# A change to a kernel

A Trainium2 kernel in raw Bass. Each change is traced through the code before it is run; then its result is given, and at the end why.

## The inputs

From the reference program:

~~~python
D_MODEL = 1024
BATCH = 1
SEQ = 2048
DEPTH = 1
HEAD_DIM = 64
ATTN_WIDTH = D_MODEL // 2
N_HEADS = ATTN_WIDTH // HEAD_DIM
N_KV_HEADS = 2
KV_GROUP = N_HEADS // N_KV_HEADS
KV_WIDTH = N_KV_HEADS * HEAD_DIM
WINDOW = 128
ATTN_BLOCK = 128
ROPE_THETA = 10000.0
NEG_INF = -1e30
LRU_WIDTH = D_MODEL - ATTN_WIDTH
LRU_BLOCKS = 8
LRU_BLOCK_DIM = LRU_WIDTH // LRU_BLOCKS
CONV_WIDTH = 4
LRU_C = 8.0
MIX_WIDTH = ATTN_WIDTH + LRU_WIDTH
IN_WIDTH = ATTN_WIDTH + 2 * KV_WIDTH + 2 * LRU_WIDTH
N_EXPERTS = 64
TOP_K = 8
N_GROUPS = 8
TOPK_GROUPS = 4
D_EXPERT = D_MODEL // 4
ROUTED_SCALE = 2.5
MOE_BLOCK = 128
ALPHA = (2.0 * DEPTH) ** 0.25
BETA = (8.0 * DEPTH) ** -0.25
NORM_EPS = 1e-5
kernel_name = "hymba_swa_rglru_moe_deepnorm"
_drawn_inputs = setup_inputs
def setup_inputs(seed: int = 0) -> dict:
    key = jax.random.key(seed)
    ks = jax.random.split(key, 32)
    L = DEPTH
    f32 = jnp.float32
    def nrm(k, shape, scale):
        return jax.random.normal(k, shape, f32) * scale
    u = jax.random.uniform(ks[8], (L, LRU_WIDTH), f32, minval=0.9, maxval=0.999)
    s = u ** (1.0 / LRU_C)
    lam = jnp.log(s) - jnp.log1p(-s)
    return {
        "x": nrm(ks[0], (BATCH, SEQ, D_MODEL), 1.0),
        "w_in": nrm(ks[1], (L, D_MODEL, IN_WIDTH), D_MODEL ** -0.5),
        "conv_w": nrm(ks[2], (L, CONV_WIDTH, LRU_WIDTH), CONV_WIDTH ** -0.5),
        "conv_b": nrm(ks[3], (L, LRU_WIDTH), 0.02),
        "w_rg": nrm(ks[4], (L, LRU_BLOCKS, LRU_BLOCK_DIM, LRU_BLOCK_DIM), LRU_BLOCK_DIM ** -0.5),
        "b_rg": nrm(ks[5], (L, LRU_WIDTH), 0.02),
        "w_ig": nrm(ks[6], (L, LRU_BLOCKS, LRU_BLOCK_DIM, LRU_BLOCK_DIM), LRU_BLOCK_DIM ** -0.5),
        "b_ig": nrm(ks[7], (L, LRU_WIDTH), 0.02),
        "lam": lam,
        "sinks": nrm(ks[9], (L, N_HEADS), 0.5),
        "g_attn": 1.0 + nrm(ks[10], (L, ATTN_WIDTH), 0.02),
        "g_lru": 1.0 + nrm(ks[11], (L, LRU_WIDTH), 0.02),
        "w_out": nrm(ks[12], (L, MIX_WIDTH, D_MODEL), MIX_WIDTH ** -0.5 * BETA),
        "ln1_g": 1.0 + nrm(ks[13], (L, D_MODEL), 0.02),
        "ln1_b": nrm(ks[14], (L, D_MODEL), 0.02),
        "w_router": nrm(ks[15], (L, D_MODEL, N_EXPERTS), D_MODEL ** -0.5),
        "e_bias": nrm(ks[16], (L, N_EXPERTS), 0.01),
        "w_gate": nrm(ks[17], (L, N_EXPERTS, D_MODEL, D_EXPERT), D_MODEL ** -0.5),
        "w_up": nrm(ks[18], (L, N_EXPERTS, D_MODEL, D_EXPERT), D_MODEL ** -0.5),
        "w_down": nrm(ks[19], (L, N_EXPERTS, D_EXPERT, D_MODEL), D_EXPERT ** -0.5 * BETA),
        "ws_gate": nrm(ks[20], (L, D_MODEL, D_EXPERT), D_MODEL ** -0.5),
        "ws_up": nrm(ks[21], (L, D_MODEL, D_EXPERT), D_MODEL ** -0.5),
        "ws_down": nrm(ks[22], (L, D_EXPERT, D_MODEL), D_EXPERT ** -0.5 * BETA),
        "ln2_g": 1.0 + nrm(ks[23], (L, D_MODEL), 0.02),
        "ln2_b": nrm(ks[24], (L, D_MODEL), 0.02),
    }
def setup_inputs(seed=0):
    import zlib
    import numpy as np
    out = dict(_drawn_inputs(seed))
    spreads = {}
    factors = {'b_rg': 4.924, 'b_ig': 4.215, 'sinks': 4.88, 'ln2_g': 2.912, 'ln2_b': 2.849}
    for name, (base, spread) in spreads.items():
        noise = np.random.default_rng([zlib.crc32(name.encode()), seed]).standard_normal(out[name].shape)
        drawn = base * np.exp(spread * noise) if base else spread * noise
        out[name] = __import__('jax').numpy.asarray(drawn.astype(out[name].dtype))
    for name, factor in factors.items():
        out[name] = (out[name] * factor).astype(out[name].dtype)
    return out
~~~

## The kernel

This version passes the check below. Parts that the changes do not touch are left out, as marked.

~~~python
from contextlib import ExitStack
import numpy as np
import concourse.bass as bass
from concourse import mybir
P = 128
D = 1024
SEQ = 2048
TILES = SEQ // P
KC = D // P
HD = 64
HEADS = 8
KVH = 2
ATT = 512
LRU = 512
LC = LRU // P
TAPS = 4
IN_W = 1792
Q_COL, KV_COL, XR_COL, YG_COL = 0, 512, 768, 1280
GROUP = 4
GT = GROUP * P
GROUPS = TILES // GROUP
EXPERTS = 64
TOP_K = 8
EGROUPS = 8
EG_SIZE = EXPERTS // EGROUPS
TOPK_GROUPS = 4
FE = 256
# ... lines 28 to 30 left out
QUADS = 4
QP = P // QUADS
FEATS = D // QUADS
PIECE = ROW_W // QUADS
WIDE = PIECE + EXPERTS // QUADS
ROWS = SEQ + P
ALPHA = 2.0 ** 0.25
EPS = 1e-5
NEG = -1e30
LRU_C = 8.0
W_SLOTS = 2
# ... lines 42 to 47 stand in the diff
WORDS = BLOCKS + AHEAD
NEXT_BIT, RANK_BIT, FIRST_BIT = 6, 12, 19
F = mybir.dt.float32
FR = mybir.dt.float32r
I32 = mybir.dt.int32
U32 = mybir.dt.uint32
ALU = mybir.AluOpType
ACT = mybir.ActivationFunctionType
AX = mybir.AxisListType
def carry_wait(eng, passed):
    eng.sem_inc(passed, 1)
# ... lines 59 to 75 left out
def bcast(ap, axis, n):
    pairs = [list(x) for x in ap.ap]
    pairs.insert(axis, [0, n])
    return bass.AP(tensor=ap.tensor, offset=ap.offset, ap=pairs)
def wo_view(raw_gu):
    return raw_gu[:].rearrange("p s k n -> p (s k n)").rearrange("p (k n) -> p k n", n=D)
def mixed_view(raw_d, n):
    return raw_d[:, 0, n, :].rearrange("p (k n) -> p k n", k=KC)
def mixer(nc, x, w_in, conv_w, conv_b, w_rg, b_rg, w_ig, b_ig, lam, sinks, g_attn, g_lru,
          ident, ident_h, cos_h, sin_h, mask_h, maskf_h, split_d, mixed, ssa, ssl,
          w_out, raw_gu, raw_d, wo_hi, wo_lo, shared, early):
    wo_in, wohi_s, wolo_s, mixed_in = early
    spent = []
    with ExitStack() as ctx:
        def sb(name, shape, dt=F):
            return ctx.enter_context(nc.sbuf_tensor(name, shape, dt))
        def sem(name):
            spent.append(nc.alloc_semaphore(name=name))
# ... lines 94 to 106 left out
        rows = sb("rows", [(TAPS + 5) * LC, P])
# ... lines 108 to 111 left out
        sp = sb("sp", [P, 8, LC])
# ... lines 113 to 122 left out
        V = sb("V", [P, GROUP + 1, P])
# ... lines 124 to 127 left out
        mx, nm, ds, es, den, dtot, rden = (small[:, i, :] for i in range(7))
# ... lines 129 to 229 left out
        def _(sp_):
# ... lines 231 to 247 left out
            def load_wo(q):
                dst = wo_view(raw_gu)[:, 2 * q:2 * q + 2, :]
                if q >= 2:
                    sp_.dma_start(dst, w_out[0, 2 * q * P:(2 * q + 2) * P, :].rearrange("(k p) n -> p k n", p=P)).then_inc(wo_in[q], 16)
                    return
                for j in range(KVH):
                    rows = w_out[0, j * ATT // KVH:(j + 1) * ATT // KVH, :].rearrange("(c d) n -> d c n", d=HD)
                    sp_.dma_start(dst[j * HD:(j + 1) * HD], rows[:, 2 * q:2 * q + 2, :]).then_inc(wo_in[q], 16)
# ... lines 256 to 319 left out
            for n in range(2):
                sp_.dma_start(mixed_view(raw_d, n), mixed[n]).then_inc(mixed_in[n], 16)
# ... lines 322 to 365 left out
        def _(act):
            with nc.allow_non_contiguous_dma("small constants"):
                act.dma_start(lamc, lam[0].rearrange("(c p) -> p c", p=P)).then_inc(ident_lam_in, 16)
                act.dma_start(rows[0:TAPS * LC, :], conv_w[0].rearrange("k (c p) -> (k c) p", p=P)).then_inc(rows_in, 16)
                for i, v in ((0, conv_b), (1, b_rg), (2, b_ig), (4, g_lru)):
                    at = (TAPS + i) * LC
                    act.dma_start(rows[at:at + LC, :], v[0].rearrange("(c p) -> c p", p=P)).then_inc(rows_in, 16)
                at = (TAPS + 3) * LC
# ... lines 374 to 560 left out
        def _(dve):
            def low_x(t, g):
                u = T["x", t, g]
                dve.wait_ge(xhi_s, GROUP * g + t + 1)
                at = slice(t * P, (t + 1) * P)
# ... lines 566 to 628 left out
            def gate(c, g):
# ... lines 630 to 635 left out
            def rope_part(part, i):
# ... lines 637 to 647 left out
                last = nc.vector.tensor_tensor(r1[:, :, 1, :], v[:, :, 0, :], s1, ALU.mult)
                if part:
                    if i % GROUP == GROUP - 1:
                        nc.vector.tensor_copy(V[:, 0, :], u.tile[:, P:2 * P])
                    last = nc.vector.tensor_copy(V[:, i % GROUP + 1, :], u.tile[:, P:2 * P])
# ... lines 653 to 969 left out
class Step:
    def __init__(self, turn, k):
        self.n, self.turn, self.slot = turn * 2 + k, turn + k // 2, k % 2
    def next(self):
        return Step(self.turn, 1) if self.slot == 0 else Step(self.turn, 2)
    def wait(self, eng, sem, behind=0, per=1, of=None):
        eng.wait_ge(sem, (self.n + 1 - behind) * per + ((of - per) if of else 0))
# ... lines 977 to 979 left out
    def wait_slot(self, eng, sems, behind=0, per=1):
# ... lines 981 to 983 left out
def two_deep(eng, steps, head, tail):
# ... lines 985 to 997 left out
    last = steps // 2 - 1
# ... lines 999 to 1001 left out
def loads_ahead(eng, steps, load, store, last_store=None):
# ... lines 1003 to 1007 left out
    turn = steps // 2 - 2
# ... lines 1009 to 1011 left out
def output_and_route(nc, passed, x, w_out, ln1_g, ln1_b, w_router, e_bias, ident, before_h, mixed, ssa, ssl,
# ... lines 1013 to 1015 left out
    HALF = KC // 2
    used_up = []
    routes = [(t, 2) for t in range(0, TILES, 2)]
    with ExitStack() as ctx:
        def sb(name, shape, dt=F):
            return ctx.enter_context(nc.sbuf_tensor(name, shape, dt))
        def ps(name, shape):
            return ctx.enter_context(nc.psum_tensor(name, shape, F))
        def sem(name):
            used_up.append(nc.alloc_semaphore(name=name))
# ... lines 1026 to 1028 left out
        before = sb("before", [P, EGROUPS, EGROUPS])
# ... lines 1030 to 1223 left out
        def _(dve):
# ... lines 1225 to 1266 left out
            def group_scores(r):
# ... lines 1268 to 1272 left out
                for i in range(w):
                    at = slice(i * EGROUPS, (i + 1) * EGROUPS)
                    last = nc.vector.tensor_tensor(sel[:, at, :, :], bcast(s[:, at, :], 2, 2), bcast(b, 2, 2), ALU.add)
# ... lines 1276 to 1290 left out
            def allowed(r):
# ... lines 1292 to 1297 left out
                for i in range(w):
                    last = nc.vector.max(top[:, i, :], msel[:, i, :])
                link(last)
                for i in range(w):
                    last = nc.vector.match_replace(out=rep[:, i, :], in_to_replace=top[:, i, :], in_values=msel[:, i, :],
# ... lines 1303 to 1361 left out
        def _(pe):
# ... lines 1363 to 1380 left out
            def first_tile():
                pe.wait_ge(mhi_s, 1)
                for part, (left, right) in enumerate(passes):
                    for k in range(KC):
                        acc, k0 = (psA, 0) if k < HALF else (psL, HALF)
# ... lines 1386 to 1395 left out
            def turn(n):
# ... lines 1397 to 1438 left out
def gather_rows(nc, htab, to, at, done):
    nc.gpsimd.indirect_dma_start(out=to[:], out_offset=None, in_=htab,
                                 in_offset=bass.IndirectOffsetOnAxis(ap=at[:, 0:1], axis=0)).then_inc(done, 16)
def gather_pieces(nc, hcut, to, at, done):
    for g in range(QUADS):
        nc.gpsimd.indirect_dma_start(out=to[:, g, 0:PIECE], out_offset=None, in_=hcut.rearrange("r a w -> (r a) w"),
                                     in_offset=bass.IndirectOffsetOnAxis(ap=at[:, g:g + 1], axis=0)).then_inc(done, 16)
def place_and_share(nc, ident, consts, place_in, mask, cum, dpf, dbf, table, n_turns, idx, pidx, tails_s, xg, gi, gi_s, x_in,
# ... lines 1447 to 1449 left out
    hT, hT_hi, hT_lo, away, split, guhi_s, gulo_s, loaded = first_weights
# ... lines 1451 to 1453 left out
    with ExitStack() as ctx:
        def sb(name, shape, dt=F):
            return ctx.enter_context(nc.sbuf_tensor(name, shape, dt))
        def ps(name, shape):
            return ctx.enter_context(nc.psum_tensor(name, shape, F))
        def sem(name):
            return ctx.enter_context(nc.semaphore(name))
# ... lines 1461 to 1488 left out
        be = sb("be", [P, 4, 2])
# ... lines 1490 to 1525 left out
        y_s = sem("y4_s")
# ... lines 1527 to 1543 left out
        def _(sp):
# ... lines 1545 to 1554 left out
            def store(n):
                sp.wait_ge(out_s, n + 1)
                sp.dma_start(acc[n * P:(n + 1) * P, :], out[n % 2][:]).then_inc(acc_out[n % 2], 16)
# ... lines 1558 to 1566 left out
            sp.dma_start(acc[SEQ:ROWS, :], zeros[:]).then_inc(pads_out, 16)
# ... lines 1568 to 1604 left out
        def _(act):
# ... lines 1606 to 1616 left out
            def high_HT(n):
                act.wait_ge(HTps_s, n + 1)
                if n:
                    act.wait_ge(y_s, n)
                nc.scalar.activation(HT_hi[:], psH[:, 0:FE].rearrange("p (a b) -> p a b", a=2), ACT.Copy).then_inc(HThi_s, 1)
            def places(n):
                if compared(n):
                    act.wait_ge(away_s, n // 3 + 1)
                else:
# ... lines 1626 to 1630 left out
                    for k in range(TOP_K):
                        last = nc.scalar.activation(away[n % 2][:, k, :], iota[:, 0:P], ACT.Abs, scale=-1.0, bias=dpf[:, n, k:k + 1])
                    last.then_inc(abs_s, 1)
# ... lines 1634 to 1645 left out
            for raw, hi, lo in d_pieces:
                nc.scalar.activation(hi, raw, ACT.Copy).then_inc(shared_hi_s, 1)
            for n in range(EARLY):
                if n + 1 < EARLY:
                    silu(n + 1)
                high_HT(n)
                if n + 3 < EARLY:
                    high(n + 3)
# ... lines 1654 to 1661 stand in the diff
                for t in dispatched(n):
                    places(t)
                if n == EARLY - 3:
                    for t in dispatched(n + 1):
                        places(t)
        @block.vector
        def _(dve):
            done = [0]
# ... lines 1670 to 1685 left out
            def finish(n):
                dve.wait_ge(y_s, n + 1)
# ... lines 1688 to 1704 left out
            def positions():
# ... lines 1706 to 1709 left out
                for n in range(TILES):
                    last = nc.vector.max(d8[:, n, :], dm[:, n, :])
                link(last)
# ... lines 1713 to 1727 left out
            def indices():
# ... lines 1729 to 1736 left out
                for a in range(QUADS):
                    for g in range(QUADS):
                        last = nc.vector.tensor_scalar(pidx[a * QP:(a + 1) * QP, :, g], odd[g * QP:(g + 1) * QP], float(QUADS), float(a),
                                                       ALU.mult, ALU.add)
                last.then_inc(idx_s, 1)
# ... lines 1742 to 1757 left out
            def codes():
# ... lines 1759 to 1761 left out
                at = be[:, 0, :]
# ... lines 1763 to 1826 left out
        def _(pe):
            pe.wait_ge(cast_s, 3)
            nc.tensor.matmul(psC[:, 0:EXPERTS], ones[:], cumb[:, TILES, :], start=True, stop=True).then_inc(count_s, 1)
            def row_ranks():
                pe.wait_ge(tri_s, 1)
                for hf in range(2):
                    t8 = slice(hf * 8, hf * 8 + 8)
# ... lines 1834 to 1867 left out
            def down(n):
# ... lines 1869 to 1874 left out
                for hf in range(2):
                    for part, (left, right) in enumerate(((HT_hi, 0), (HT_hi, 1), (HT_lo, 0))):
# ... lines 1877 to 1881 left out
                m.then_inc(y_s, 1)
# ... lines 1883 to 1889 left out
            down(0)
            for n in range(1, EARLY):
                turn_H(n)
                if n + 2 < EARLY:
                    gate_up(n + 2, (0,))
                    down(n)
                    gate_up(n + 2, (1, 2))
                for t in dispatched(n):
                    dispatch(t)
                if n == EARLY - 2:
                    nc.tensor.matmul(psD[:, 0:BLOCKS], zr[:, 0:P], zr[:], start=False, stop=True, skip_group_check=True).then_inc(disp_s, 1)
# ... lines 1901 to 1910 stand in the diff
        def sb(name, shape, dt=F):
            return ctx.enter_context(nc.sbuf_tensor(name, shape, dt))
        def ps(name, shape):
            return ctx.enter_context(nc.psum_tensor(name, shape, F))
        def sem(name):
            return ctx.enter_context(nc.semaphore(name))
        HALF = KC // 2
        gu_hi, gu_lo = gu[:, :, 0], gu[:, :, 1]
# ... lines 1919 to 1935 left out
        gate_in, up_in, down_in = loaded
        si_s = sem("si_s")
# ... lines 1938 to 1955 left out
        y_s = [sem(f"y5_s{i}") for i in range(2)]
        block = ctx.enter_context(nc.Block())
        def load(eng, ap, high):
            _, v = nc.values_load_multi_w_load_instructions(
                ap, engines=[eng.engine], min_val=0, max_val=high,
                skip_runtime_bounds_check_because="the tables hold block counts and expert numbers clamped on the chip")
# ... lines 1962 to 1964 left out
        class Entry:
            def __init__(self, word):
                self.word = word
            def expert(self):
# ... lines 1969 to 1976 left out
            def slot(self):
# ... lines 1978 to 1980 left out
        def entries(eng, first, n):
            ap = table[0:1, first:first + n] if isinstance(first, int) else table[0:1, bass.ds(first, n)]
            return [Entry(v) for v in load(eng, ap, (1 << FIRST_BIT + 1) - 1)]
        GU_SPLITS = 2
        def parts(raw, slot):
            def piece(t, at, k):
                return t[:, bass.ds(at, 1) if not isinstance(at, int) else slice(at, at + 1), k, :].rearrange("p a k n -> p (a k) n")
            for t, hi, lo, k in ((wgu, gu_hi, gu_lo, slice(0, HALF)), (wgu, gu_hi, gu_lo, slice(HALF, KC)),
                                 (wd, d_hi, d_lo, slice(0, FE // P))):
                yield piece(t, raw, k), piece(hi, slot, k), piece(lo, slot, k)
        def when_first(eng, entry, body):
            with eng.If(entry.first() > 0):
                body()
            with eng.Else():
                eng.sem_inc(passed, 1)
        def steps(i):
            for n in range(TURN):
                s = Step(i * (TURN // 2) + n // 2, n % 2)
                yield n, s, n % 2
        def turns(eng, body):
            nt = eng.value_load(n_turns[0:1, 0:1], min_val=0, max_val=BLOCKS // TURN)
            with eng.Fori(0, BLOCKS // TURN // BUNCH) as j:
                with eng.If(j * BUNCH < nt):
                    with eng.Fori(0, BUNCH // 2) as q:
                        for side in range(2):
# ... lines 2006 to 2008 left out
                            with eng.Else():
                                eng.sem_inc(passed, 1)
                with eng.Else():
                    eng.sem_inc(passed, 1)
            return nt
        @block.sync
        def _(sp):
            with sp.Fori(0, EXPERTS // W_SLOTS - 1) as i:
# ... lines 2017 to 2022 stand in the diff
                            sp.wait_ge(dlo_s, before)
# ... lines 2024 to 2033 stand in the diff
                carry_wait(sp, passed)
# ... lines 2035 to 2042 stand in the diff
                pool.wait_ge(acc_out[k], 16 * EARLY // 2)
            nc.gpsimd.memset(xg[1][1][:, :, PIECE:WIDE], 0.0).then_inc(tails_s, 1)
            for side in range(2):
                to = 1 - side
                if side:
                    pool.wait_ge(turned[1], 1)
                    pool.wait_ge(pairw_s[0], 1)
                nc.gpsimd.tensor_copy(gi[0][to][:], idx[:, 2 + 2 * side:3 + 2 * side]).then_inc(gi_s, 1)
                pool.wait_ge(gi_s, 3 + 2 * side)
                gather_rows(nc, htab, xg[0][to], gi[0][to], x_in[0][to])
                if side:
                    pool.wait_ge(odd_turned, 1)
                nc.gpsimd.tensor_copy(gi[1][to][:], pidx[:, 1 + side, :]).then_inc(gi_s, 1)
                pool.wait_ge(gi_s, 4 + 2 * side)
# ... lines 2057 to 2062 stand in the diff
                    carry_wait(pool, passed)
                    to = 1 - side
                    if k:
# ... lines 2066 to 2078 stand in the diff
                    pool.wait_ge(x_in[k][side], ((nt + AHEAD // TURN + 1 - side) >> 1) * 16 * (QUADS if k else 1))
            carry_wait(pool, passed)
        @block.scalar
        def _(act):
            def high_x(nth, slot):
                if slot:
                    act.wait_ge(odd_turned, nth)
                    nc.scalar.activation(xT_hi[1][:], xF[:, 0:KC, :], ACT.Copy).then_inc(odd_xhi, 1)
# ... lines 2087 to 2090 left out
            def gather_index(s, k, to):
                act.wait_ge((turned[1], odd_turned)[k], s.turn + 2)
                carry_wait(act, passed)
                if k:
                    nc.scalar.activation(gi[1][to][:], pidx[:, bass.ds(s.turn + AHEAD // 2, 1), :].rearrange("p a g -> p (a g)"),
                                         ACT.Copy).then_inc(next_gi_s, 1)
                else:
                    nc.scalar.activation(gi[0][to][:], idx[:, bass.ds(s.n + AHEAD, 1)], ACT.Copy).then_inc(next_gi_s, 1)
            def scatter_index(s, k):
                act.wait_ge(added[k], s.turn * 16)
                carry_wait(act, passed)
                nc.scalar.activation(si[k][:], idx[:, bass.ds(s.n, 1)], ACT.Copy).then_inc(si_s, 1)
            def high(src, dst, done):
# ... lines 2104 to 2123 stand in the diff
                    high(src, hi, dhi_s)
            def silu(nth, slot, products):
                act.wait_ge(gu_s, nth)
                if products is not None:
                    act.wait_ge(H_s, products)
                nc.scalar.activation(sg[:], psG[slot][:, 0:FE], ACT.Silu).then_inc(silu_s, 1)
            high(*pieces[2][0:2], dhi_s)
            when_first(act, block0, lambda: split_gate_up(block0, None))
# ... lines 2132 to 2135 left out
            def body(i, side, pair):
                nexts = entries(act, i * TURN + 1, TURN + 1)
                for n, s, k in steps(i):
                    s.wait(act, HTps_s)
                    nc.scalar.activation(HT_hi[:], psH[:, 0:FE].rearrange("p (a b) -> p a b", a=2), ACT.Copy).then_inc(HThi_s, 1)
                    high_x(s.turn + 2, k)
# ... lines 2142 to 2144 left out
                    s.wait(act, yps_s[0])
                    scatter_index(s, k)
                    nc.scalar.activation(y[k][:, 0:512], psY[:, 0, :], ACT.Copy).then_inc(y_s[0], 1)
# ... lines 2148 to 2150 left out
        def _(dve):
            def turn_x(nth, side, landed):
# ... lines 2153 to 2156 left out
                carry_wait(dve, passed)
# ... lines 2158 to 2161 left out
            def low_x(nth, slot):
                if slot:
# ... lines 2164 to 2166 left out
                for h in range(2):
                    dve.wait_ge(xhi_s[h], nth)
                    at = slice(h * HALF, (h + 1) * HALF)
                    nc.vector.tensor_tensor(xT_lo[0][:, at, :], psX[h][:], xT_hi[0][:, at, :], ALU.subtract).then_inc(xlo_s[h], 1)
            def low(n, src, hi, dst):
                nc.vector.tensor_tensor(dst, src, hi, ALU.subtract).then_inc(dlo_s if n == 2 else gulo_s, 1)
            block0, block1 = entries(dve, 0, 2)
            pieces = list(parts(0, 1))
            def split_first(n):
                dve.wait_ge(*((dhi_s, 1) if n == 2 else (guhi_s, n + 1)))
                carry_wait(dve, passed)
                low(n, *pieces[n])
            def split(entry, n):
                raw = within(entry.next() & 1, 0, 1)
                src, hi, lo = list(parts(raw, 1 - entry.slot()))[n]
# ... lines 2182 to 2185 left out
                carry_wait(dve, passed)
                low(n, src, hi, lo)
            def pair_weight(entry, nth, slot, side=None):
                if slot:
                    dve.wait_ge(odd_wturn, nth)
                    carry_wait(dve, passed)
                    nc.vector.tensor_copy(pairw[1][:], psW[:, bass.ds(entry.column(), 1)]).then_inc(pairw_s[1], 1)
                    return
                dve.wait_ge(x_in[0][side], nth * 16)
                carry_wait(dve, passed)
                nc.vector.tensor_copy(pairw[0][:], xg[0][side][:, bass.ds(entry.expert() + D, 1)]).then_inc(pairw_s[0], 1)
            def product(nth, slot, weighed):
                dve.wait_ge(silu_s, nth)
                dve.wait_ge(pairw_s[slot], weighed)
# ... lines 2200 to 2218 left out
            def body(i, side, pair):
                nexts = entries(dve, i * TURN + 1, TURN + 1)
                for n, s, k in steps(i):
                    s.wait(dve, HThi_s)
# ... lines 2223 to 2225 left out
                    s.wait(dve, H_s)
# ... lines 2227 to 2233 left out
                    s.wait(dve, yps_s[1])
                    dve.wait_ge(added[k], s.turn * 16)
                    nc.vector.tensor_copy(y[k][:, 512:], psY[:, 1, :]).then_inc(y_s[1], 1)
# ... lines 2237 to 2240 left out
        def _(pe):
            def turn_x(nth, side, landed):
                pe.wait_ge(x_in[0][side], landed * 16)
                carry_wait(pe, passed)
                rows = xg[0][side][:, 0:D].rearrange("p (q c) -> p c q", c=KC)
# ... lines 2246 to 2251 left out
            def turn_weights(nth):
# ... lines 2253 to 2255 left out
                carry_wait(pe, passed)
                nc.tensor.transpose(psW[:], xF[:, KC, :], ident[:]).then_inc(odd_wturn, 1)
            def gate_up_high(nth, slot, entry, seen):
# ... lines 2259 to 2267 left out
                carry_wait(pe, passed)
# ... lines 2269 to 2273 left out
            def gate_up_low(nth, slot, entry, seen):
# ... lines 2275 to 2280 left out
                carry_wait(pe, passed)
# ... lines 2282 to 2299 left out
            def body(i, side, pair):
                words = entries(pe, i * TURN, TURN + 2)
                for n, s, k in steps(i):
                    w, r = words[n].slot(), words[n].rank()
                    gate_up_low(s.n + 2, 1 - k, words[n + 1], s.turn + 1 + k)
                    for h in range(2):
                        s.wait(pe, y_s[h], behind=1)
                    pe.wait_ge(dlo_s, r)
                    carry_wait(pe, passed)
                    s.wait(pe, HThi_s)
                    carry_wait(pe, passed)
                    for h in range(2):
                        for part, (left, right) in enumerate(((HT_hi, d_hi), (HT_hi, d_lo), (HT_lo, d_hi))):
                            if h == 0 and part == 2:
                                s.wait(pe, HTlo_s)
                                carry_wait(pe, passed)
# ... lines 2316 to 2323 left out
                    carry_wait(pe, passed)
# ... lines 2325 to 2334 left out
def share_and_norm(nc, passed, ident, ln2_g, ln2_b, hT_d, acc, out, raw_gu, raw_d, shared_in, hT_in, n_turns, added):
    LATE = TILES - EARLY
    with ExitStack() as ctx:
        def sb(name, shape, dt=F):
            return ctx.enter_context(nc.sbuf_tensor(name, shape, dt))
        def ps(name, shape):
            return ctx.enter_context(nc.psum_tensor(name, shape, F))
        def sem(name):
            return ctx.enter_context(nc.semaphore(name))
# ... lines 2344 to 2385 left out
        y_s = sem("y6_s")
# ... lines 2387 to 2417 left out
        def _(sp):
            def load_z(t):
                sp.dma_start(z[:, t, :], acc[t * P:(t + 1) * P, :]).then_inc(z_in[t], 16)
# ... lines 2421 to 2430 left out
            for k in range(2):
                sp.wait_ge(added[k], nt * (16 * TURN // 2))
                carry_wait(sp, passed)
# ... lines 2434 to 2445 left out
        def _(pool):
# ... lines 2447 to 2456 left out
            def at(t):
                return slice(t, t + 1)
            def factors(t):
                link(nc.gpsimd.tensor_tensor(rstd[:, at(t)], ve[:, at(t)], nhalf[:], ALU.pow))
                nc.gpsimd.tensor_tensor(nmr[:, at(t)], nmean[:, at(t)], rstd[:, at(t)], ALU.mult).then_inc(factor_s, 1)
# ... lines 2462 to 2466 left out
            def mean(t):
                pool.wait_ge(total_s, other.index(t) + 1)
                nc.gpsimd.tensor_scalar(nmean[:, at(t)], total[:, at(t)], -1.0 / D, None, ALU.mult).then_inc(nmean_s, 1)
# ... lines 2470 to 2474 left out
            def last_factor(t):
                pool.wait_ge(stat_s, 3 * own.index(t) + 3)
                link(nc.gpsimd.tensor_scalar(ve[:, at(t)], mv[:, t, 1:2], EPS, None, ALU.add))
                nc.gpsimd.tensor_tensor(rstd[:, at(t)], ve[:, at(t)], nhalf[:], ALU.pow).then_inc(last_s, 1)
# ... lines 2479 to 2494 left out
        def _(act):
# ... lines 2496 to 2507 left out
            def high_HT(n):
                j = n - EARLY
                act.wait_ge(HTps_s, j + 1)
                if j:
                    act.wait_ge(y_s, j)
# ... lines 2513 to 2554 left out
        def _(dve):
# ... lines 2556 to 2573 left out
            def add_shared(n):
                dve.wait_ge(y_s, n - EARLY + 1)
# ... lines 2576 to 2635 left out
        def _(pe):
# ... lines 2637 to 2664 left out
            def down(n):
# ... lines 2666 to 2671 left out
                for hf in range(2):
                    for part, (left, right) in enumerate(((HT_hi, 0), (HT_hi, 1), (HT_lo, 0))):
# ... lines 2674 to 2678 left out
                m.then_inc(y_s, 1)
# ... lines 2680 to 2682 left out
            for n in range(EARLY, TILES):
# ... lines 2684 to 2686 left out
                down(n)
                if n + 2 < TILES:
                    gate_up(n + 2, (1, 2))
def decoder_layer(nc, x, w_in, conv_w, conv_b, w_rg, b_rg, w_ig, b_ig, lam, sinks, g_attn, g_lru, w_out,
                  ln1_g, ln1_b, w_router, e_bias, w_gate, w_up, w_down, ws_gate, ws_up, ws_down, ln2_g, ln2_b,
# ... lines 2692 to 2697 left out
    acc = nc.dram_tensor("acc", [ROWS, D], F).ap()
    with ExitStack() as ctx:
        def sb(name, shape, dt=F):
            return ctx.enter_context(nc.sbuf_tensor(name, shape, dt))
# ... lines 2702 to 2707 left out
        passed = ctx.enter_context(nc.semaphore("passed"))
        with ExitStack() as under:
            def sbu(name, shape, dt, side):
                return under.enter_context(nc.sbuf_tensor(name, shape, dt, side=side))
# ... lines 2712 to 2721 left out
        raw_gu = sb("raw_gu", [P, W_SLOTS, KC, 2 * FE])
        raw_d = sb("raw_d", [P, W_SLOTS, FE // P, D])
        early = ([ctx.enter_context(nc.semaphore(f"wo_in{i}")) for i in range(KC // 2)],
                 ctx.enter_context(nc.semaphore("wohi_s")), ctx.enter_context(nc.semaphore("wolo_s")),
                 [ctx.enter_context(nc.semaphore(f"mixed_in{i}")) for i in range(2)])
        out_weights = ExitStack()
        out_weights.enter_context(nc.sbuf_tensor("gap_wo", [P, 96], F, side="right"))
        wo_hi, wo_lo = (out_weights.enter_context(nc.sbuf_tensor(n, [P, KC, D], FR, side="right")) for n in ("wo_hi", "wo_lo"))
        spent = mixer(nc, x, w_in, conv_w, conv_b, w_rg, b_rg, w_ig, b_ig, lam, sinks, g_attn, g_lru,
              ident, ident_h, cos_h, sin_h, mask_h, maskf_h, split_d, mixed, ssa, ssl,
              w_out, raw_gu, raw_d, wo_hi, wo_lo, shared, early)
        loaded = [ctx.enter_context(nc.semaphore(n)) for n in ("gate_in", "up_in", "down_in")]
        shared_in = ctx.enter_context(nc.semaphore("shared_in"))
        hT_in = [ctx.enter_context(nc.semaphore(f"hT6_in{i}")) for i in range(HT_AHEAD)]
        kept_out = [ctx.enter_context(nc.semaphore(f"kept_out{i}")) for i in range(2)]
        added = [ctx.enter_context(nc.semaphore(f"added{i}")) for i in range(2)]
        row_out = [ctx.enter_context(nc.semaphore(f"row_out{i}")) for i in range(2)]
        hT_out = [ctx.enter_context(nc.semaphore(f"hT_out{i}")) for i in range(2)]
        wt_out = [ctx.enter_context(nc.semaphore(f"wt_out{i}")) for i in range(2)]
        shared_hi_s = ctx.enter_context(nc.semaphore("ahead_hi_s"))
        shared_lo_s = ctx.enter_context(nc.semaphore("ahead_lo_s"))
        first_in = [ctx.enter_context(nc.semaphore(f"first_in{i}")) for i in range(2)]
        shared_gu_s = ctx.enter_context(nc.semaphore("shared_gu_s"))
        def prefetch_shared(eng):
            load_expert(eng, *(w.unsqueeze(1) for w in (ws_gate, ws_up, ws_down)), 0, 1, raw_gu, raw_d, [shared_in] * 3)
        def prefetch_shared_again(eng):
            load_expert(eng, *(w.unsqueeze(1) for w in (ws_gate, ws_up, ws_down)), 0, 0, raw_gu, raw_d, [shared_in] * 3)
        def prefetch_hT(eng):
# ... lines 2750 to 2760 stand in the diff
            def sbr(name, shape):
                return routing.enter_context(nc.sbuf_tensor(name, shape, F))
            s_hi = routing.enter_context(nc.sbuf_tensor("s_hi", [P, KC, 2 * FE], FR))
            mask = sbr("mask", [P, TILES, EXPERTS])
            cum = sbr("cum", [P, TILES + 1, EXPERTS])
            dpf = sbr("dpf", [P, TILES, TOP_K])
            dbf = sbr("dbf", [P, TILES, TOP_K])
            consts = (sbr("trif", [P, P]), sbr("iota", [P, BLOCKS]), sbr("token", [P, 2 * TILES]), sbr("blockno", [P, 2]))
            psG0 = routing.enter_context(nc.psum_tensor("psG0", [P, 2 * FE], F))
            psO = routing.enter_context(nc.psum_tensor("psO", [P, 2, 512], F))
            ahead = (s_hi, raw_gu_lo[:, 1], [psG0[:], psO[:, 0, :]], psO, shared_in, shared_hi_s, shared_lo_s, first_in, shared_gu_s)
# ... lines 2772 to 2778 left out
            spent = output_and_route(nc, passed, x, w_out, ln1_g, ln1_b, w_router, e_bias, ident, before_h, mixed,
                             ssa[:], ssl[:], htab, hcut, hT_d, mask, cum, raw_gu, raw_d, wo_hi, wo_lo, early, prefetch_shared,
                             row_out, hT_out, wt_out, acc, kept_out, spent, ahead, load_consts)
            out_weights.close()
            xg = [[gathered.enter_context(nc.sbuf_tensor(f"xg{i}", shape, F, side="right"))]
                  for i, shape in enumerate(([P, ROW_W], [P, QUADS, WIDE]))]
            gi = [[gathered.enter_context(nc.sbuf_tensor(f"gi{i}_{p}", [P, n], I32, side="right")) for p in range(2)]
                  for i, n in enumerate((1, QUADS))]
            pidx = gathered.enter_context(nc.sbuf_tensor("pidx", [P, WORDS // 2, QUADS], I32, side="right"))
            gathered.enter_context(nc.sbuf_tensor("gap_gu", [P, 112], F, side="right"))
            tails_s = gathered.enter_context(nc.semaphore("tails_s"))
            gi_s = gathered.enter_context(nc.semaphore("gi_s"))
            x_in = [[gathered.enter_context(nc.semaphore(f"xg_in{i}_{p}")) for p in range(2)] for i in range(2)]
# ... lines 2792 to 2799 left out
            first_split.enter_context(nc.sbuf_tensor("held_half", [P, 2, KC, 2 * FE], FR, side="right"))
            guhi_s = gathered.enter_context(nc.semaphore("guhi_s"))
            gulo_s = gathered.enter_context(nc.semaphore("gulo_s"))
            acc_out = [gathered.enter_context(nc.semaphore(f"acc_out{i}")) for i in range(2)]
            place_and_share(nc, ident, consts, place_in, mask, cum, dpf, dbf, table, n_turns, idx, pidx, tails_s, xg, gi, gi_s, x_in,
                            shared_in, raw_gu, raw_d, htab, hcut, hT_d, acc, prefetch_first, prefetch_second, row_out, hT_out, wt_out, kept_out, acc_out, spent, ahead,
                            (hT4, hT4_hi, hT4_lo, away4, gu[:, 1], guhi_s, gulo_s, loaded))
        first_split.close()
        gathered.enter_context(nc.sbuf_tensor("held_whole", [P, 2, 2, KC, 2 * FE], FR, side="right"))
        y = [sb(f"y5_{i}", [P, D]) for i in range(2)]
        si = [sb(f"si{i}", [P, 1], I32) for i in range(2)]
        experts(nc, passed, w_gate, w_up, w_down, ident, htab, hcut, acc, table, n_turns, idx, pidx, tails_s, xg, gi, gi_s, x_in, acc_out, gu, guhi_s, gulo_s, raw_gu, raw_d,
                loaded, y, si, added,
                prefetch_shared_again, prefetch_hT)
        gathered.close()
        share_and_norm(nc, passed, ident, ln2_g, ln2_b, hT_d, acc, out, raw_gu, raw_d, shared_in, hT_in, n_turns, added)
# ... lines 2816 to 2839 left out
def kernel(**inputs):
# ... lines 2841 to 2847 left out
    for name in _INS + list(consts):
        a = _np.ascontiguousarray(inputs[name] if name in inputs else consts[name])
        arrays[f"in_{name}_dram"] = a
        args.append(nc.dram_tensor(f"in_{name}_dram", a.shape, _mybir.dt.from_np(a.dtype), kind="ExternalInput").ap())
    for i, (shape, dtype) in enumerate(_OUTS):
        dt = _mybir.dt.from_np(_np.dtype(dtype))
        args.append(nc.dram_tensor(f"out_{i}_dram", shape, dt, kind="ExternalOutput").ap())
# ... lines 2855 to 2858 left out
~~~

## The check

Each version is built for the chip and then run in the instruction-level simulator with its race detector on. The run must end, and the outputs must be finite and agree with the reference within bounds. A version can fail by a data race, a semaphore race, a deadlock, NaN or inf, wrong values, a read of memory that it has not written, or a refusal by the build. The simulator fills memory that was never written with NaN and refuses most reads of bytes that still belong to an earlier tile.

## Change 1, to the kernel above

~~~diff
--- before.py
+++ after.py
@@ -42,6 +42,7 @@
 AHEAD = 6
 EARLY = 8
 HT_AHEAD = 6
+GU_PARTS, D_PARTS = 4, 2
 TURN = 2
 BUNCH = 8
 WO_EARLY = 2
@@ -1654,8 +1655,8 @@
                 if n == EARLY - 2:
                     act.wait_ge(gu_s, EARLY)
                     act.wait_ge(disp_s, TILES)
-                    act.wait_ge(loaded[0], 16)
-                    act.wait_ge(loaded[1], 16)
+                    act.wait_ge(loaded[0], 16 * GU_PARTS)
+                    act.wait_ge(loaded[1], 16 * GU_PARTS)
                     for at in halves:
                         nc.scalar.activation(split[:, 0, at, :], raw_gu[:, 0, at, :], ACT.Copy).then_inc(guhi_s, 1)
                     continue
@@ -1901,10 +1902,21 @@
                     table_row()
                 if n + 2 >= EARLY:
                     down(n)
-def load_expert(eng, w_gate, w_up, w_down, expert, slot, wgu, wd, loaded, by_run=False):
-    for w, sm, dst in zip((w_gate, w_up, w_down), loaded, (wgu[:, slot, :, 0:FE], wgu[:, slot, :, FE:], wd[:, slot])):
-        rows = "(p k) n -> p k n" if by_run and w is not w_down else "(k p) n -> p k n"
-        eng.dma_start(dst, w[0, expert].rearrange(rows, p=P)).then_inc(sm, 16)
+def weight_parts(w, dst, down, by_run=False):
+    n = D_PARTS if down else GU_PARTS
+    each = (FE // P if down else KC) // n
+    rows = w.rearrange("a (p k) n -> p (a k) n" if by_run and not down else "a (k p) n -> p (a k) n", p=P)
+    for q in range(n):
+        at = slice(q * each, (q + 1) * each)
+        yield dst[:, at, :], rows[:, at, :]
+def load_expert(eng, w_gate, w_up, w_down, expert, slot, wgu, wd, loaded, in_parts=False):
+    gate, up = wgu[:, slot, :, 0:FE], wgu[:, slot, :, FE:]
+    for w, sm, dst in zip((w_gate, w_up, w_down), loaded, (gate, up, wd[:, slot])):
+        if in_parts:
+            for to, rows in weight_parts(w[0, expert:expert + 1], dst, w is w_down, by_run=True):
+                eng.dma_start(to, rows).then_inc(sm, 16)
+        else:
+            eng.dma_start(dst, w[0, expert].rearrange("(k p) n -> p k n", p=P)).then_inc(sm, 16)
 def experts(nc, passed, w_gate, w_up, w_down, ident, htab, hcut, acc, table, n_turns, idx, pidx, tails_s, xg, gi, gi_s, x_in, acc_out, gu, guhi_s, gulo_s, wgu, wd, loaded, y, si, added,
             prefetch_shared, prefetch_hT):
     with ExitStack() as ctx:
@@ -2017,6 +2029,7 @@
                 for s in range(W_SLOTS):
                     e = i * W_SLOTS + W_SLOTS + s
                     before = sp.value_load(table[0:1, bass.ds(e + WORDS, 1)], min_val=0, max_val=EXPERTS)
+                    ahead = (down_in, D_PARTS, e, 0)
                     for w, sm, dst in ((w_gate, gate_in, wgu[:, s, :, 0:FE]), (w_up, up_in, wgu[:, s, :, FE:]),
                                        (w_down, down_in, wd[:, s])):
                         if sm is down_in:
@@ -2024,10 +2037,13 @@
                         else:
                             sp.wait_ge(gulo_s, 2 * before)
                         carry_wait(sp, passed)
-                        sp.wait_ge(sm, e * 16)
-                        carry_wait(sp, passed)
-                        rows = "a (k p) n -> p (a k) n" if sm is down_in else "a (p k) n -> p (a k) n"
-                        sp.dma_start(dst, w[0, bass.ds(e, 1)].rearrange(rows, p=P)).then_inc(sm, 16)
+                        n = D_PARTS if sm is down_in else GU_PARTS
+                        for q, (to, rows) in enumerate(weight_parts(w[0, bass.ds(e, 1)], dst, sm is down_in, by_run=True)):
+                            last, of, loads, part = ahead
+                            sp.wait_ge(last, loads * (16 * of) + 16 * (part - 1))
+                            carry_wait(sp, passed)
+                            sp.dma_start(to, rows).then_inc(sm, 16)
+                            ahead = (sm, n, e, q + 1)
             for s, prefetch in enumerate((prefetch_shared, prefetch_hT)):
                 before = sp.value_load(table[0:1, WORDS + EXPERTS + s:WORDS + EXPERTS + s + 1], min_val=0, max_val=EXPERTS)
                 sp.wait_ge(dlo_s, before)
@@ -2035,8 +2051,8 @@
                 sp.wait_ge(gulo_s, 2 * before)
                 carry_wait(sp, passed)
                 prefetch(sp)
-            for sm in (gate_in, up_in, down_in):
-                sp.wait_ge(sm, 16 * EXPERTS)
+            for sm, parts_ in ((gate_in, GU_PARTS), (up_in, GU_PARTS), (down_in, D_PARTS)):
+                sp.wait_ge(sm, 16 * parts_ * EXPERTS)
         @block.gpsimd
         def _(pool):
             for k in range(2):
@@ -2057,6 +2073,13 @@
                 gather_pieces(nc, hcut, xg[1][to], gi[1][to], x_in[1][to])
             def body(i, side, pair):
                 for n, s, k in steps(i):
+                    s.wait(pool, si_s)
+                    for h in range(2):
+                        s.wait(pool, y_s[h])
+                    pool.wait_ge(added[1 - k], (s.turn + k) * 16)
+                    carry_wait(pool, passed)
+                    nc.gpsimd.indirect_dma_start(out=acc, out_offset=bass.IndirectOffsetOnAxis(ap=si[k][:, 0:1], axis=0),
+                                                 in_=y[k][:], in_offset=None, compute_op=ALU.add).then_inc(added[k], 16)
                     pool.wait_ge(next_gi_s, s.n + 1)
                     if k == 0:
                         pool.wait_ge(pairw_s[0], s.turn + 2)
@@ -2066,13 +2089,6 @@
                         gather_pieces(nc, hcut, xg[1][to], gi[1][to], x_in[1][to])
                     else:
                         gather_rows(nc, htab, xg[0][to], gi[0][to], x_in[0][to])
-                    s.wait(pool, si_s)
-                    for h in range(2):
-                        s.wait(pool, y_s[h])
-                    pool.wait_ge(added[1 - k], (s.turn + k) * 16)
-                    carry_wait(pool, passed)
-                    nc.gpsimd.indirect_dma_start(out=acc, out_offset=bass.IndirectOffsetOnAxis(ap=si[k][:, 0:1], axis=0),
-                                                 in_=y[k][:], in_offset=None, compute_op=ALU.add).then_inc(added[k], 16)
             nt = turns(pool, body)
             for k in range(2):
                 for side in range(2):
@@ -2104,20 +2120,20 @@
                 carry_wait(act, passed)
                 nc.scalar.activation(dst, src, ACT.Copy).then_inc(done, 1)
             block0, block1 = entries(act, 0, 2)
-            act.wait_ge(down_in, 16)
+            act.wait_ge(down_in, 16 * D_PARTS)
             pieces = list(parts(0, 1))
             high_x(1, 0)
             def split_gate_up(entry, before):
                 e = entry.next()
-                act.wait_ge(gate_in, e * 16 + 16)
-                act.wait_ge(up_in, e * 16 + 16)
+                act.wait_ge(gate_in, (e + 1) * (16 * GU_PARTS))
+                act.wait_ge(up_in, (e + 1) * (16 * GU_PARTS))
                 if before is not None:
                     act.wait_ge(gu_s, before)
                 for src, hi, lo in list(parts(within(e & 1, 0, 1), 1 - entry.slot()))[0:2]:
                     high(src, hi, guhi_s)
             def split_down(entry, before):
                 e = entry.next()
-                act.wait_ge(down_in, e * 16 + 16)
+                act.wait_ge(down_in, (e + 1) * (16 * D_PARTS))
                 if before is not None:
                     act.wait_ge(yps_s[1], before)
                 for src, hi, lo in list(parts(within(e & 1, 0, 1), 1 - entry.slot()))[2:]:
@@ -2750,11 +2766,11 @@
             for i in range(HT_AHEAD):
                 eng.dma_start(late_view(raw_gu, raw_d, i), hT_d[EARLY + i]).then_inc(hT_in[i], 16)
         def prefetch_first(eng):
-            load_expert(eng, w_gate, w_up, w_down, 0, 0, raw_gu, raw_d, loaded, by_run=True)
+            load_expert(eng, w_gate, w_up, w_down, 0, 0, raw_gu, raw_d, loaded, in_parts=True)
         def prefetch_second(eng):
-            for sm in loaded:
-                eng.wait_ge(sm, 16)
-            load_expert(eng, w_gate, w_up, w_down, 1, 1, raw_gu, raw_d, loaded, by_run=True)
+            for sm, n in zip(loaded, (GU_PARTS, GU_PARTS, D_PARTS)):
+                eng.wait_ge(sm, 16 * n)
+            load_expert(eng, w_gate, w_up, w_down, 1, 1, raw_gu, raw_d, loaded, in_parts=True)
         place_in = ctx.enter_context(nc.semaphore("place_in"))
         gathered = ExitStack()
         with ExitStack() as routing:
~~~

### Trace

1. The diff in order.
- Constants `GU_PARTS, D_PARTS = 4, 2`.
- Phase 4 ScalarE: waits on `loaded[0]`, `loaded[1]` go from 16 to 64.
- `weight_parts` is new. `load_expert` gets `in_parts`, giving 4 gate, 4 up and 2 down DMAs per expert, each +16 on the same three semaphores.
- Sync loop of `experts`: each weight goes out in parts; `sp.wait_ge(sm, e * 16)` becomes a wait driven by `ahead`.
- Sync tail waits: 4096, 4096, 2048.
- Pool `body`: the scatter-add moves in front of the gather (`si`, `y`, `acc`, `added`, `gi`, `xg`).
- ScalarE: `split_gate_up`, `split_down` and the first `down_in` wait are rescaled.
- `prefetch_first`/`prefetch_second`: in parts, with waits 64, 64, 32 between.

2. Shapes. Gate: `w[0, expert:expert+1]` is [1, 1024, 256]; "a (p k) n -> p (a k) n" gives [128, 8, 256]; `each` = 8 // 4 = 2, so the parts are k 0:2, 2:4, 4:6, 6:8 against `dst` [128, 8, 256]. Down: [1, 256, 1024] gives [128, 2, 1024], `each` = 1, two parts. The same layouts as before are kept: run order for gate and up, "(k p)" for down. The shared expert takes the `else` arm and keeps "(k p)". Every byte of a slot is covered once. The destination is SBUF and the source DRAM, plain copies from SP, legal.

3. Totals. Expert e adds 64 to `gate_in`, 64 to `up_in`, 32 to `down_in`. ScalarE waits (e+1)*64 and (e+1)*32, and the tail waits are 64*64 = 4096 and 32*64 = 2048. Phase 4 waits 64 for expert 0. The sums agree; no wait exceeds what is issued.

4. Does the moved scatter deadlock the Pool queue? At step n it waits for `si_s`, both `y_s` and `added[1 - k]`; the gather follows. Step n's gather fetches row block n + `AHEAD` = n + 6, three turns on, while `high_x(s.turn + 2, k)` in step n needs data from gathers issued at earlier steps or before the loop. So y of step n does not need step n's own gather. ScalarE's `scatter_index` waits `added[k] >= s.turn * 16`, which is the scatter of n-2, issued earlier on Pool. At n = 0 this is 0, and `added[1]` >= 0 is free. No cycle appears among the printed lines.

5. Does the scatter lose an ordering by moving? All its waits travel with it: `si_s`, `y_s[0]`, `y_s[1]`, `added[1 - k]`, `carry_wait`. The gather keeps `next_gi_s`, `pairw_s[0]` and its own `carry_wait`. They touch `acc` and `y` against `xg` and `htab`/`hcut`, which are disjoint. Closed.

6. The prefetches. `prefetch_first` issues four gate DMAs in a row on `gate_in`, with the next wait at 64. Several in flight on one semaphore are harmless where the wait asks for the full sum: 64 needs all four. `prefetch_second` waits 64, 64, 32 first, so expert 0 is entirely landed before expert 1's parts start, and ScalarE's waits for expert 0 are met only by expert 0. After it, expert 1's parts, two on `down_in`, are in flight with no wait between them.

7. The sync loop's first trip, i = 0, s = 0, e = 2. `ahead = (down_in, D_PARTS, e, 0)`, so gate part 0 waits `down_in` >= 2*32 + 16*(0-1) = 48. Issued so far: 32 for expert 0 (complete) and 2 x 16 for expert 1. Can the 48 be met by different increments? Yes: by down part 0 or part 1 of expert 1, or by a mix of the two DMAs' engine increments. The Trainium skill's DMA page states that completion is not FIFO per issuing engine, and that two DMAs in flight sharing a semaphore let such a wait pass early. Does the line in front, `sp.wait_ge(gulo_s, 2 * before)`, force expert 1's down to be complete? It concerns the low halves of gate/up splits, and slot 0 is freed by the split of expert 0. The printed split path for expert 0 requires only expert 0's counts, so expert 1's down may be in flight. The question stays open in the bad direction.

8. Inside a weight, e = 2, gate. Part 1: `ahead` = (gate_in, 4, 2, 1), wait 128. Part 2: wait 128 + 16 = 144. At that time parts 0 and 1 are both out, since part 1 was issued after 128 only. The value 144 can come from part 0, from part 1, or from 8 increments of each. Part 3 waits 160 with parts 1 and 2 possibly out. Up part 0 waits `gate_in` >= 176 with gate parts 2 and 3 possibly out. The same shape recurs for a middle expert, e = 32: part 2 waits 2048 + 16 = 2064; and for e = 63: 4032 + 16 = 4048.

9. Does it reach a consumer? Gate part 0 of e = 2 is issued after a `down_in` wait only; no printed line makes `gate_in` reach 128 first. The removed `sp.wait_ge(sm, e * 16)` was that line. ScalarE waits `gate_in` >= (1+1)*64 = 128 for expert 1, and part 0 of expert 2 can supply 16 of those while expert 1's part 3 is unfinished. `nc.scalar.activation(dst, src, ACT.Copy)` would then read slot 1 with nothing ordering it after that write. Later experts are alike: after the last gate part of e, only 64e + 48 is waited before the up parts, and part 0 of e+1 has no wait on 64(e+1).

10. Could the up waits close step 9? Up part 0 waits `gate_in` >= 64e+48, up part 1 waits `up_in` >= 64e, and down part 0 waits `up_in` >= 64e+48. None covers the fourth gate part. Down part 1 waits `down_in` >= 32e. Nothing printed orders it.

11. Slot reuse itself keeps `gulo_s` and `dlo_s` waits before each weight, once per weight and ahead of all its parts, so overwriting a slot too early is not the issue.

12. Weighing. Shapes, totals and the Pool reorder hold. The fault is the one-part lag: partial thresholds 48, 144, 160, 176 stand while two DMAs on that semaphore may be outstanding, and `gate_in` >= 128 can be helped by the next expert's part. The ambiguity of the intermediate waits is structural, on the loop's first trip. The data hazard on the weight slot is its consequence. The forecast is a report of a semaphore race, with some doubt left only about whether the checker treats DMAs of one queue as finishing in order.

Verdict before the run: it fails with a semaphore race (chance of passing: 22 in 100).

### Result

The version failed with a semaphore race.

~~~text
SemaphoreRace: SP (I-8326) waits for semaphore $174 down_in >= 48, which can be met by SP (I-7238) (incremented it to 48) and also by SP (I-7239) (incremented it to 64): on hardware the wait may pass after either.
~~~

## Trying a fix

Steps 7 to 9 found it: `down_in` >= 48 is expert 2's first wait; expert 1's parts I-7238 and I-7239 supply 48 and 64 in either order. Each part must wait for everything already issued on its own semaphore, which also covers `gate_in` and `up_in`.

~~~diff
--- before.py
+++ after.py
@@ -2030,5 +2030,4 @@
                     e = i * W_SLOTS + W_SLOTS + s
                     before = sp.value_load(table[0:1, bass.ds(e + WORDS, 1)], min_val=0, max_val=EXPERTS)
-                    ahead = (down_in, D_PARTS, e, 0)
                     for w, sm, dst in ((w_gate, gate_in, wgu[:, s, :, 0:FE]), (w_up, up_in, wgu[:, s, :, FE:]),
                                        (w_down, down_in, wd[:, s])):
@@ -2040,9 +2039,7 @@
                         n = D_PARTS if sm is down_in else GU_PARTS
                         for q, (to, rows) in enumerate(weight_parts(w[0, bass.ds(e, 1)], dst, sm is down_in, by_run=True)):
-                            last, of, loads, part = ahead
-                            sp.wait_ge(last, loads * (16 * of) + 16 * (part - 1))
+                            sp.wait_ge(sm, e * (16 * n) + 16 * q)
                             carry_wait(sp, passed)
                             sp.dma_start(to, rows).then_inc(sm, 16)
-                            ahead = (sm, n, e, q + 1)
             for s, prefetch in enumerate((prefetch_shared, prefetch_hT)):
                 before = sp.value_load(table[0:1, WORDS + EXPERTS + s:WORDS + EXPERTS + s + 1], min_val=0, max_val=EXPERTS)
~~~

Expert 2 now waits for `gate_in` 128, `up_in` 128 and `down_in` 64, all that was issued; later parts add 16 each. No newer increment can stand in for a counted one, and ScalarE's waits hold too. Parts of one weight no longer overlap, but different weights may. Every awaited DMA is already issued, so no cycle arises. The doubt is a fault hidden in the moved scatter or in left-out lines. Chance of passing: 79 in 100.

The patched version passed the check.

The run confirms the patch; no chip ran it. It cures the fault but over-orders: in the loop, parts of one weight no longer overlap, though the change let them. "Each part must wait" is too strong: the full count before part 0 suffices. "Parts of one weight no longer overlap" is untrue of the prefetches, unchanged, and "expert 2's first wait" stands behind `sp.wait_ge(gulo_s, 2 * before)`.

## Why change 1 failed

The Trainium skill's DMA page says that completion is not FIFO per issuing engine. Among DMA increments, an uncounted one is safe only when ordered after the wait or the counted increments. The wait for 48 counts only one of expert 1's two down parts, and `prefetch_second` issues both with nothing between them, so neither order holds for the other part. The removed `sp.wait_ge(sm, e * 16)` asked for every increment issued so far on its semaphore.

On a chip the reported wait alone only paces issue, because `gulo_s` guards the slot. ScalarE's miscounts could bring the stale reads that the page reports; no chip run shows one.

The trace in hindsight. Step 7 decided it, by deriving the threshold and naming the rival sources. Step 4 leans on left-out lines, and step 7 on the unseen table value `before`. Step 9 is wrong that gate part 0 of expert 2 is issued "after a `down_in` wait only": the `gulo_s` wait stands in front of it too.

The result settles step 12's doubt: for a wait below the sum issued, the checker does not take the increments of two DMAs of one queue, with no wait between them, as landing in order. Step 9's second fault is not in the message. The patched version removes it too, at the prefetch boundary as well as inside the loop, since part 0 of every weight there first waits for the full count of that weight's earlier experts.

To carry over. When one DMA is split into parts on a shared semaphore, check every wait below the total issued: it identifies a part only if every increment that it does not count is ordered after the wait or after the increments that it counts.
